# A change to a kernel

A Trainium2 kernel in raw Bass. Each change is traced through the code before it is run; then its result is given, and at the end why.

## The inputs

From the reference program:

~~~python
D_MODEL = 1024
BATCH = 1
SEQ = 256
DEPTH = 2
N_HEADS = 8
N_KV_HEADS = 2
HEAD_DIM = 64
Q_PER_KV = N_HEADS // N_KV_HEADS
ATTN_WIDTH = N_HEADS * HEAD_DIM
KV_WIDTH = N_KV_HEADS * HEAD_DIM
N_BRANCH = 3
CMP_LEN = 32
CMP_STRIDE = 16
CMP_HIDDEN = 128
SEL_LEN = 64
SEL_TOPK = 16
N_LOCAL_SEL = 2
WINDOW = 512
Q_BLOCK = 64
CONV_WIDTH = D_MODEL // 2
CONV_KERNEL = 31
MIX_WIDTH = ATTN_WIDTH + CONV_WIDTH
IN_WIDTH = ATTN_WIDTH + 6 * KV_WIDTH + N_HEADS * N_BRANCH + 2 * CONV_WIDTH
ROPE_THETA = 500000.0
ROPE_DIM = HEAD_DIM // 4
D_FF = 7 * D_MODEL // 2
N_EXPERTS = 8
TOP_K = 2
MOE_BLOCK = 128
EPS = 1e-6
MEM_LEN = 256
MLA_HEADS = 6
MLA_NOPE = 64
MLA_ROPE = 32
MLA_V = 64
MLA_Q_RANK = 256
MLA_KV_RANK = 128
ROPE_THETA_2 = 10000.0
DIFF_HEADS = 6
DIFF_HD = 32
MOBA_HEADS = 4
MOBA_HD = 64
MOBA_BLOCK = 256
MOBA_TOPK = 3
MOBA_Q_CHUNK = 32
Q_BLOCK_2 = 128
CROSS_HEADS = 4
CROSS_HD = D_MODEL // CROSS_HEADS
D_FF_2 = 4 * D_MODEL
NEG = -1e30
N_ALIBI = DIFF_HEADS + MOBA_HEADS
def setup_inputs(seed=0):
    out = dict(first_inputs(seed))
    for name, value in second_inputs(seed + 1).items():
        if name != "x":
            out[name + "_2"] = value
    return out
def setup_inputs(seed=0):
    import zlib
    import numpy as np
    out = dict(_drawn_inputs(seed))
    spreads = {}
    factors = {'q_norm_g': 4.873,
     'k_norm_g': 3.84,
     'cmp_pos_k': 6.464,
     'attn_norm_2': 4.487,
     'mla_q_norm_2': 8.0,
     'mla_kv_norm_2': 8.0,
     'diff_lambda_q1_2': 5.278,
     'diff_lambda_k1_2': 8.0,
     'diff_sub_norm_2': 7.083,
     'cross_norm_2': 8.0,
     'mem_norm_2': 8.0,
     'mlp_norm_2': 2.89,
     'final_norm_2': 2.845}
    for name, (base, spread) in spreads.items():
        noise = np.random.default_rng([zlib.crc32(name.encode()), seed]).standard_normal(out[name].shape)
        drawn = base * np.exp(spread * noise) if base else spread * noise
        out[name] = jnp.asarray(drawn.astype(out[name].dtype))
    for name, factor in factors.items():
        out[name] = (out[name] * factor).astype(out[name].dtype)
    return out
~~~

## The kernel

This version passes the check below. Parts that the changes do not touch are left out, as marked.

~~~python
from contextlib import ExitStack
import numpy as np
import concourse.bass as bass
from concourse import mybir
F32 = mybir.dt.float32
F32R = mybir.dt.float32r
I32 = mybir.dt.int32
U32 = mybir.dt.uint32
ALU = mybir.AluOpType
ACT = mybir.ActivationFunctionType
AX = mybir.AxisListType.X
P = 128
S = 256
T = S // P
# ... lines 15 to 23 left out
NCMP = (S - CMP_LEN) // CMP_STRIDE + 1
# ... lines 25 to 32 left out
J1 = F1 // 512
EXPERTS = 8
SLOTS = P
MLA_H, NOPE, MROPE, MLA_V, QR, KVR = 6, 64, 32, 64, 256, 128
# ... lines 37 to 44 left out
SPLITS = 3
AHEAD = SPLITS - 1
# ... lines 47 to 50 left out
MOE_PIECES = 6 * J1
MOE_HALVES = 4 * J1
# ... lines 53 to 58 left out
class Count:
    def __init__(self):
        self.raw = self.split = self.piece = self.half = self.lin = self.turn = self.mix = 0
        self.norm = self.seen = self.rs = self.pow = self.unit = self.pt = self.hid = self.down = self.ffn = self.misc = 0
def build(nc, a, out):
    ctx = ExitStack()
    with ctx:
        def sb(name, shape, dt=F32):
            return ctx.enter_context(nc.sbuf_tensor(name, shape, dt))
        def sem(name):
            return ctx.enter_context(nc.semaphore(name))
        PS = ctx.enter_context(nc.psum_tensor("PS", [P, 8, BANK], F32))
        ring = sb("ring", [P, RING, PIECE])
        Wh = sb("Wh", [P, SPLITS, PIECE], F32R)
        Wl = sb("Wl", [P, SPLITS, PIECE], F32R)
        X = sb("X", [P, T, D])
        H = sb("H", [P, T, D])
        HTh = sb("HTh", [P, KC, S], F32R)
        latent_at = nc.sbuf_base
        HTl = sb("HTl", [P, KC, S], F32R)
        lat = nc.alloc_sbuf_tensor_at("lat", [P, KC * S], F32, offset=latent_at)
        proj = sb("proj", [P, T, IN2])
        scr_at = nc.sbuf_base
        scr = sb("scr", [P, 6656])
        def over_scr(name, first, shape):
            return nc.alloc_sbuf_tensor_at(name, shape, F32R, offset=scr_at + 4 * first)
        SM = sb("SM", [P, 2, 4, S])
# ... lines 86 to 89 left out
        before = sb("before", [P, P])
        slot_no = sb("slot_no", [P, P])
        causal = sb("causal", [P, S])
        cmask = sb("cmask", [P, T, 16])
        cvalid = sb("cvalid", [P, T])
        dist = sb("dist", [P, T, S])
# ... lines 96 to 104 left out
        rowi = sb("rowi", [P, S], I32)
# ... lines 106 to 121 left out
        hid = sb("hid", [P, 2, 30])
# ... lines 123 to 136 left out
        QT = scr[:, 0:24 * S].rearrange("p (m s) -> p m s", s=S)
        CT = scr[:, 4096:4096 + CC * (S + TAPS - 1)].rearrange("p (c s) -> p c s", c=CC)
        Y = scr[:, 5248:5248 + CC * S].rearrange("p (c s) -> p c s", c=CC)
        SQ = scr[:, 4096:4096 + CC * S].rearrange("p (c s) -> p c s", c=CC)
        kblk = PT[:].rearrange("p a b c d -> p (a b c d)")[0:HD, 0:2 * CMP_LEN * 30].rearrange(
            "p (v l n) -> p v l n", v=2, l=CMP_LEN)
        QM = lat[:, 0:T * MLA_H * 96].rearrange("p (t h d) -> p t h d", t=T, h=MLA_H)
        CQT = lat[:, 1152:1152 + 3 * S].rearrange("p (k s) -> p k s", s=S)
        KVH = scr[:, 19 * S:19 * S + T * MLA_H * P].rearrange("p (t n) -> p t n", t=T)
        MEM = scr[:, 0:T * D].rearrange("p (t d) -> p t d", t=T)
        CQ = MEM
        CQT8 = scr[:, 2048:4096].rearrange("p (k s) -> p k s", s=S)
        CKT8 = scr[:, 4096:6144].rearrange("p (k s) -> p k s", s=S)
# ... lines 150 to 164 stand in the diff
        w_ld = [sem(f"w_ld{s}") for s in range(RING)]
        w_hi = sem("w_hi")
        w_lo = sem("w_lo")
        w_half = sem("w_half")
        lin_full = sem("lin_full")
        lin_out = sem("lin_out")
        turned = sem("turned")
        turn_out = sem("turn_out")
        pow_in = sem("pow_in")
# ... lines 174 to 188 left out
        hid_full = sem("hid_full")
        hid_act = sem("hid_act")
# ... lines 191 to 193 left out
        hid_T = sem("hid_T")
# ... lines 195 to 221 left out
        e_xh = sem("e_xh")
        e_xg = sem("e_xg")
        e_dt = sem("e_dt")
        e_dts = sem("e_dts")
        e_gu = sem("e_gu")
        e_act = sem("e_act")
        e_rows = sem("e_rows")
        e_tr = sem("e_tr")
        e_th = sem("e_th")
# ... lines 231 to 236 stand in the diff
        pool_seq = sem("pool_seq")
        out_st = sem("out_st")
        def col1(layer, name, n=1, off=0):
            c = layer * C1W + C1[name] + off
            return cols[:, c:c + n]
        def col2(layer, name, n=1, off=0):
            c = 2 * C1W + layer * C2W + C2[name] + off
            return cols[:, c:c + n]
        router_w = cols[:, 2 * (C1W + C2W):].rearrange("p (k e) -> p k e", e=EXPERTS)
        def raw_slot(r, k, n, rows=P):
            return ring[0:rows, r % RING, 0:k * n].rearrange("p (k n) -> p k n", k=k)
        def split_slot(i, k, n):
            return [w[:, i % SPLITS, 0:k * n].rearrange("p (k n) -> p k n", k=k) for w in (Wh, Wl)]
# ... lines 250 to 254 left out
        def tok(t):
            return slice(t * P, t * P + P)
        def nsa_units():
            out_ = []
            for br in range(3):
                for g in range(KV_HEADS):
                    for t in range(T):
                        heads = range(g * QPK, g * QPK + QPK)
                        if br == 0:
                            kl = NCMP
                            sc = [[(QT[0:HD, h, tok(t)], kcT[:, g, 0:NCMP])] for h in heads]
# ... lines 266 to 268 left out
                        else:
# ... lines 270 to 272 left out
                            sc = [[(QT[0:HD, h, tok(t)], QT[0:HD, kslot, 0:kl])] for h in heads]
                            val = [[proj[:, kb, v0:v0 + HD] for kb in range(t + 1)] for _ in heads]
                            bias = ("shared", causal[:, S - kl:])
# ... lines 276 to 278 left out
        def mla_units():
            out_ = []
            for h0, n in ((0, 4), (4, 2)):
                for t in range(T):
                    kl = (t + 1) * P
                    hs = range(h0, h0 + n)
                    sc = [[(QT[0:NOPE, h, tok(t)], QT[0:NOPE, 12 + h, 0:kl]),
                           (QT[0:MROPE, 6 + h, tok(t)], QT[0:MROPE, 18, 0:kl])] for h in hs]
                    val = [[KVH[:, kb, h * P + NOPE:h * P + P] for kb in range(t + 1)] for h in hs]
                    out_.append(unit(t, kl, sc, ("shared", causal[:, S - kl:]), 96 ** -0.5, val, MLA_V,
                                     ("plain", h0 * MLA_V)))
            return out_
        def diff_units():
            out_ = []
            for g in range(3):
                for t in range(T):
                    kl = (t + 1) * P
                    ms = range(4 * g, 4 * g + 4)
                    sc = [[(QT[0:DIFF_D, m, tok(t)], QT[0:DIFF_D, 12 + m, 0:kl])] for m in ms]
# ... lines 298 to 303 left out
        def moba_units():
            out_ = []
            for t in range(T):
                kl = (t + 1) * P
                sc = [[(QT[0:64, m, tok(t)], QT[0:64, 4 + m, 0:kl])] for m in range(MOBA_H)]
# ... lines 309 to 314 left out
        def cross_units():
            out_ = []
            for g in range(2):
                for t in range(T):
                    hs = (2 * g, 2 * g + 1)
                    sc = [[(CQT8[:, 2 * h + c, tok(t)], CKT8[:, 2 * h + c, :]) for c in range(2)] for h in hs]
                    val = [[proj[:, kb, D + h * CROSS_D:D + (h + 1) * CROSS_D] for kb in range(2)] for h in hs]
                    out_.append(unit(t, S, sc, None, CROSS_D ** -0.5, val, CROSS_D,
# ... lines 323 to 335 left out
        for c in range(0, CC, 2):
            t_conv.append(([proj[:, t, GLU_A0 + (c + i) * P:GLU_A0 + (c + i + 1) * P]
                            for i in range(2) for t in range(T)],
                           CT[:, c:c + 2, TAPS - 1:TAPS - 1 + S], None))
# ... lines 340 to 342 left out
        t_hid = [([hid_rows_sb[:, v, :] for v in range(2)], hid[:], None)]
# ... lines 344 to 362 left out
        def plan():
# ... lines 364 to 377 left out
            def ffn(chunks, parts):
                for j in range(chunks + 1):
                    if j < chunks:
                        for i in range(2 * parts):
                            last = i == 2 * parts - 1
                            split(PIECE, (hid_full, c.hid + 2 * (j + 1)) if last else None)
# ... lines 384 to 386 left out
                c.hid += 2 * chunks
                c.down += chunks
            for layer in range(LAYERS):
# ... lines 390 to 393 left out
                if layer == 0:
                    ffn(J1, 2)
# ... lines 396 to 405 left out
        expert = []
        for j in range(J1):
            expert += [(g, j, half) for g in range(2) for half in range(2)]
            if j >= 1:
                expert += [(2, j - 1, half) for half in range(2)]
        expert += [(2, J1 - 1, half) for half in range(2)]
        halves = np.cumsum([not (kind >= 1 and half == 1) for kind, j, half in expert]).tolist()
        assert len(expert) == MOE_PIECES and halves[-1] == MOE_HALVES
# ... lines 414 to 419 stand in the diff
            return 2 * parts * (j + 1) + 2 * max(j - 1, 0)
        block = ctx.enter_context(nc.Block())
        @block.sync
        def _(sp):
            c = Count()
            freed = range(0)
            users = []
            def load(src, k, n, rows=P):
# ... lines 428 to 444 left out
            def ffn(ws, wd, chunks):
                for j in range(chunks + 1):
                    if j < chunks:
# ... lines 448 to 459 left out
            sp.dma_start(rowi[:], a["positions_2"].to_broadcast([P, S])).then_inc(const_ld, 16)
            for layer in range(LAYERS):
# ... lines 462 to 471 left out
                if layer == 0:
                    ffn([a["ffn_w_gate"][0], a["ffn_w_up"][0]], a["ffn_w_down"][0], J1)
            base = len(users)
            c.lin += 2
            def moe_src(e, i):
                kind, j, half = expert[i]
                if kind < 2:
                    w3 = a["moe_w_gate"] if kind == 0 else a["moe_w_up"]
# ... lines 480 to 494 left out
            with sp.Fori(0, last) as it:
                e0 = sp.snap(it & 7)
                e1 = sp.snap((it + 1) & 7)
                for e, i in ((e0, 0), (e0, first_down), (e1, 0), (e1, first_down)):
                    sp.lower_ap_dma(moe_src(e, i))
                for i in range(RING, MOE_PIECES + RING):
                    done = sp.snap(it * MOE_PIECES + (i - RING + 1))
# ... lines 502 to 532 left out
            for t in range(T):
                sp.wait_ge(x_done, t + 1)
                sp.dma_start(out[0, tok(t), :], H[:, t, :]).then_inc(out_st, 16)
            sp.wait_ge(out_st, 16 * T)
        @block.gpsimd
        def _(pool):
# ... lines 539 to 567 left out
            pool.affine_select(out=causal[:, P:S], in_=causal[:, P:S], compare_op=ALU.is_ge, fill=MASKED,
# ... lines 569 to 588 left out
        def _(pe):
# ... lines 590 to 600 left out
            def product(out_, hi, lo, w, wcol, start, stop):
                high, low = (part[wcol] for part in w)
                pe.matmul(out_, hi, high, start=start, stop=False)
                pe.matmul(out_, hi, low, start=False, stop=False)
                return pe.matmul(out_, lo, high, start=False, stop=stop)
# ... lines 606 to 610 left out
            def linear(n, late=None, mid=None, after_tile=None):
                banks = [lin_bank() for _ in range(T)]
                for half in range(2):
# ... lines 614 to 616 left out
                    for t in range(T):
                        normed(half, t)
                        for i in range(HALF):
                            kc = half * HALF + i
                            mm = product(PS[:, banks[t], 0:n], HTh[:, kc, tok(t)], HTl[:, kc, tok(t)], w,
# ... lines 622 to 630 left out
            def linear_by_tile(n, between):
                banks = [lin_bank() for _ in range(T)]
                w = [None, None]
                for t in range(T):
                    for half in range(2):
# ... lines 636 to 638 left out
                        for i in range(HALF):
                            kc = half * HALF + i
                            mm = product(PS[:, banks[t], 0:n], HTh[:, kc, tok(t)], HTl[:, kc, tok(t)], w[half],
# ... lines 642 to 644 left out
                        elif t == 1:
# ... lines 646 to 695 left out
            def attention(units):
# ... lines 697 to 702 left out
                def scores(i):
# ... lines 704 to 706 left out
                    for m, pairs in enumerate(un["scores"]):
                        for k, (q, key) in enumerate(pairs):
                            mm = pe.matmul(PS[:, 2 * (u % 2) + m // 2, (m % 2) * S:(m % 2) * S + un["kl"]],
# ... lines 710 to 741 left out
                c.unit += len(units)
                c.pt = xs[-1]
                pe.wait_ge(o_out, c.unit)
            def ffn(chunks, gated, after_tile, turns):
                parts = 2 if gated else 1
                def hidden(j):
                    for g in range(parts):
                        for half in range(2):
                            w = split_slot(piece(), HALF, 512)
# ... lines 751 to 756 stand in the diff
                                    kc = half * HALF + i
                                    mm = product(PS[:, bank, :], HTh[:, kc, tok(t)], HTl[:, kc, tok(t)], w,
                                                 (slice(None), i), kc == 0, kc == KC - 1)
                                if g == parts - 1 and half == 1:
                                    mm.then_inc(hid_full, 1)
                                if (j, g, half, t) == (0, 0, 0, 0):
# ... lines 763 to 768 stand in the diff
                        bank = 2 * t + 1 if gated else 2 * t + j % 2
                        for i in range(4):
                            mm = pe.transpose(PS[:, bank, i * P:i * P + P], hm[:, t, i * P:i * P + P], ident[:])
# ... lines 772 to 777 stand in the diff
                                pe.wait_ge(hid_T, c.hid + 2 * j + t + 1)
# ... lines 779 to 785 stand in the diff
                def down_last(j):
                    w = [None, None]
                    for t in range(T):
                        pe.wait_ge(hid_T, c.hid + 2 * j + t + 1)
                        for half in range(2):
                            if t == 0:
                                w[half] = split_slot(piece(), 2, D)
# ... lines 793 to 799 stand in the diff
                            elif t == 1:
                                mm.then_inc(w_half if half == 0 else down_done, 1)
                                if half == 0 and turns:
                                    turn_tile(0)
                for j in range(chunks + 1):
                    if j < chunks:
# ... lines 806 to 813 stand in the diff
            def moe():
                bank = lin_bank()
                normed(1, 1)
                for t in range(T):
                    for kc in range(KC):
                        mm = product(PS[:, bank, t * 8:t * 8 + 8], HTh[:, kc, tok(t)], HTl[:, kc, tok(t)],
                                     (rw_hi, rw_lo), (slice(None), kc), kc == 0, kc == KC - 1)
                mm.then_inc(lin_full, 1)
                bank = lin_bank()
# ... lines 823 to 830 left out
                pe.wait_ge(routed, 1)
                steps = pe.value_load(nit[0:1, 0:1], min_val=EXPERTS, max_val=2 * EXPERTS)
                def gather():
                    for k in range(KC):
                        for t in range(T):
                            mm = pe.matmul(PS[:, 6 + k // 4, (k % 4) * P:(k % 4) * P + P],
                                           H[:, t, k * P:k * P + P], disp[:, t, :], start=(t == 0), stop=(t == T - 1))
                        if k % 4 == 3:
# ... lines 839 to 846 stand in the diff
                    at = [0]
                    def part():
                        at[0] += 1
                        pe.wait_ge(e_lo, it * MOE_PIECES + at[0])
                        return base + at[0] - 1
                    def gate_up(j, g):
                        for half in range(2):
                            w = split_slot(part(), HALF, 512)
                            for i in range(HALF):
                                kc = half * HALF + i
                                mm = product(PS[:, 2 * (j % 2) + g, :], xgh[:, kc, :], xgl[:, kc, :], w,
                                             (slice(None), i), kc == 0, kc == KC - 1)
                            mm.then_inc(e_gu if (g, half) == (1, 1) else e_half, 1)
                    def turn_rows(j):
                        pe.wait_ge(e_rows, it * J1 + (j + 1))
# ... lines 862 to 865 left out
                    def down(j):
                        pe.wait_ge(e_T, it * J1 + (j + 1))
                        for half in range(2):
                            w = split_slot(part(), 2, D)
                            for i in range(2):
                                k = 2 * half + i
                                for n in range(2):
                                    mm = product(PS[:, 4 + n, :], hmh[:, k, :], hml[:, k, :], w,
                                                 (slice(None), i, slice(n * 512, n * 512 + 512)),
                                                 j == 0 and k == 0, j == J1 - 1 and k == 3)
# ... lines 876 to 882 stand in the diff
                    for k in range(2, 4):
                        pe.wait_ge(e_acc, it * 4 + (k - 1))
                        combine(k)
                    for j in range(1, J1):
                        gate_up(j, 0)
                        turn_rows(j - 1)
                        if j == 1:
                            pe.wait_ge(e_acc, it * 4 + 3)
                            for t in range(T):
                                mm = pe.transpose(PS[:, 6, t * P:t * P + P], disp[:, t, :], ident[:])
                            mm.then_inc(e_dt, 1)
                        gate_up(j, 1)
                        down(j - 1)
                    turn_rows(J1 - 1)
                    pe.wait_ge(e_disp, it + 2)
                    pe.wait_ge(e_dts, it + 1)
# ... lines 899 to 905 stand in the diff
                        pe.wait_ge(e_acc, steps * 4 + (k - 1))
                    combine(k)
                pe.wait_ge(e_acc, steps * 4 + 4)
            pe.wait_ge(const_ok, CONST_OK)
            pe.wait_ge(const_ld, 16 * 6)
            pe.wait_ge(x_ld, 16)
            for half in range(2):
                turn_half(X, half)
            for layer in range(LAYERS):
# ... lines 915 to 928 left out
                for j in range(PE_TAPS):
                    mm = pe.matmul(PS[:, bank, 0:S], tap_matrix(j), CT[:, CC - 1, j:j + S], start=(j == 0),
# ... lines 931 to 945 left out
                for v in range(2):
                    for g in range(2):
                        mm = pe.matmul(PS[0:NCMP, bank, (2 * v + g) * HD:(2 * v + g + 1) * HD],
                                       hid[:, v, g * NCMP:(g + 1) * NCMP], cw2[:, layer, v, :], start=True, stop=True)
# ... lines 950 to 957 left out
                for k in range(CC):
                    mm = pe.matmul(PS[:, bank, 0:S], mean_w[:], Y[:, k, :], start=(k == 0), stop=(k == CC - 1))
# ... lines 960 to 963 left out
                for t in range(T):
                    for k in range(CC):
                        mm = pe.matmul(PS[:, bank, t:t + 1], SQ[:, k, tok(t)], mean_w[:, 0:1], start=(k == 0),
# ... lines 967 to 970 left out
                mm = pe.matmul(PS[:, bank, 0:S], ones[:], diag[:].rearrange("p t s -> p (t s)"), start=True, stop=True)
# ... lines 972 to 976 left out
                if layer == 0:
                    ffn(J1, True, lambda: (added(x0 + 2), turn_half(X, 1)), True)
# ... lines 979 to 982 left out
            for layer in range(LAYERS):
# ... lines 984 to 997 left out
                linear_plain(lambda kc, t: CQT[:, kc, tok(t)], 2, 576, 288)
                linear_plain(lambda kc, t: CQT[:, 2, tok(t)], 1, 768, 384)
# ... lines 1000 to 1025 left out
        def _(act):
            c = Count()
            past_moe = [False]
            def ahead():
                limit = len(raw_of) if past_moe[0] else before_moe
                while c.split < min(c.piece + AHEAD, limit):
# ... lines 1032 to 1034 left out
                    if i >= SPLITS and not before_moe <= i < before_moe + SPLITS:
                        act.wait_ge(*pe_done[i - SPLITS])
                    n = size_of[i]
                    act.activation(Wh[:, i % SPLITS, 0:n], ring[:, r % RING, 0:n], ACT.Copy).then_inc(w_hi, 1)
                    c.split += 1
            def norm(gains, blocks):
                for half, t in blocks:
                    c.norm += 1
                    act.wait_ge(norm_tr, c.norm)
                    for i in range(HALF):
                        k = half * HALF + i
                        ins = act.activation(HTh[:, k, tok(t)], PS[:, 2 * t + half, i * P:i * P + P], ACT.Copy,
# ... lines 1047 to 1116 left out
            def ffn(chunks, gated, gains=None):
                parts = 2 if gated else 1
                p0 = c.piece
                row_scale()
                for j in range(chunks):
                    c.piece = p0 + after_hidden(j, parts)
                    ahead()
                    for t in range(T):
                        q = c.hid + 2 * j + t
                        act.wait_ge(hid_full, q + 1)
                        if q >= 2:
                            act.wait_ge(hid_rows, q - 1)
# ... lines 1129 to 1141 stand in the diff
                c.piece = p0 + (2 * parts + 2) * chunks - 1
                ahead()
                if gains is not None:
                    norm(gains, BY_TILE[0:2])
                    c.piece += 1
                    ahead()
                    norm(gains, BY_TILE[2:4])
            def moe(gains):
                c.lin += 2
# ... lines 1151 to 1153 left out
                steps = act.value_load(nit[0:1, 0:1], min_val=EXPERTS, max_val=2 * EXPERTS)
                base, raw = c.piece, raw_of[-1 + before_moe] + 1
                act.wait_ge(*pe_done[before_moe - 1])
                def high_rows(first):
                    for h in range(2):
                        act.wait_ge(e_gath, first + h)
                        for i in range(HALF):
                            k = h * HALF + i
                            ins = act.activation(xgh[:, k, :], PS[:, 6 + h, i * P:i * P + P], ACT.Copy,
# ... lines 1163 to 1171 stand in the diff
                    at = [0]
                    def split_to(n):
# ... lines 1174 to 1187 stand in the diff
                                           ACT.Copy).then_inc(e_hi, 1)
                            at[0] += 1
                    def silu(j):
                        act.wait_ge(e_gu, it * J1 + (j + 1))
                        if j >= 2:
                            act.wait_ge(e_rows, it * J1 + (j - 1))
                        act.activation(sil[:, j % 2, :], PS[:, 2 * (j % 2), :], ACT.Silu).then_inc(e_act, 1)
                    def high_turned(j):
                        act.wait_ge(e_tr, it * J1 + (j + 1))
                        act.activation(hmh[:], PS[:, 2 * (j % 2), :].rearrange("p (k s) -> p k s", k=4),
                                       ACT.Copy).then_inc(e_th, 1)
                    split_to(AHEAD)
                    output(it)
                    split_to(at_gate_up(0) + AHEAD)
                    silu(0)
                    for j in range(1, J1):
                        split_to(6 * j + AHEAD)
                        high_turned(j - 1)
                        if j == 1:
                            act.wait_ge(e_dt, it + 1)
                            act.activation(dispT[:].rearrange("p t s -> p (t s)"), PS[:, 6, 0:2 * P],
                                           ACT.Copy).then_inc(e_dts, 1)
                        split_to(at_gate_up(j) + AHEAD)
                        silu(j)
                    split_to(MOE_PIECES)
                    high_turned(J1 - 1)
                    high_rows(it * 2 + 3)
                output(steps)
            for layer in range(LAYERS):
# ... lines 1217 to 1243 left out
                act.activation(Y[:, CC - 1, :], PS[:, 4 + (c.lin - 1) % 4, 0:S], ACT.Identity,
# ... lines 1245 to 1264 left out
                if layer == 0:
                    ffn(J1, True, col1(1, "attn", 8))
# ... lines 1267 to 1329 left out
        def _(dve):
# ... lines 1331 to 1340 left out
            def ahead():
                limit = len(raw_of) if past_moe[0] else before_moe
                while c.split < min(c.piece + AHEAD, limit):
# ... lines 1344 to 1346 left out
                    dve.tensor_tensor(Wl[:, i % SPLITS, 0:n], ring[:, r % RING, 0:n],
                                      Wh[:, i % SPLITS, 0:n].bitcast(F32), ALU.subtract).then_inc(w_lo, 1)
                    c.split += 1
            def low_scaled(dst, src, hi, gains, width):
                for k in range(HALF):
                    ins = dve.scalar_tensor_tensor(out=dst[:, k, :], in0=src[:, k * width:(k + 1) * width],
                                                   scalar=gains[:, k:k + 1], in1=hi[:, k, :].bitcast(F32),
                                                   op0=ALU.mult, op1=ALU.subtract)
                return ins
            def turn_mix(batches, batches_hi):
                for (_, lo, _), (_, hi, _) in zip(batches, batches_hi):
                    c.mix += 1
                    dve.wait_ge(mix_hi, c.mix)
                    dve.tensor_tensor(lo, PS[:, c.turn % 4, :].rearrange("p (m s) -> p m s", m=2),
                                      hi.bitcast(F32), ALU.subtract).then_inc(turn_out, 1)
# ... lines 1362 to 1378 left out
            def norm(gains, blocks):
                for half, t in blocks:
# ... lines 1381 to 1383 left out
                    low_scaled(HTl[:, ks, tok(t)], PS[:, 2 * t + half, :], HTh[:, ks, tok(t)], gains[:, ks],
# ... lines 1385 to 1408 left out
            def rotate(x1, x2, cos, sin, n, half, signal=None):
# ... lines 1410 to 1417 left out
                dve.tensor_tensor(x1, r[0], r[1], ALU.subtract)
# ... lines 1419 to 1423 left out
            def conv_ops(layer, k0, k1):
                for k in range(k0, k1):
                    j, ch = CONV_OPS[k]
                    src = CT[:, ch, j:j + S]
# ... lines 1428 to 1436 left out
            def attention(units, between=None):
# ... lines 1438 to 1441 left out
                def mask(i):
# ... lines 1443 to 1447 left out
                    raw = PS[:, 2 * (u % 2):2 * (u % 2) + 2, :].rearrange("p b (m s) -> p (b m) s", s=S)[:, 0:n, 0:kl]
# ... lines 1449 to 1451 left out
                    elif un["bias"][0] == "shared":
# ... lines 1453 to 1465 left out
                def end(i):
# ... lines 1467 to 1472 left out
                    kind = un["end"]
                    if kind[0] == "plain":
                        dst = H[:, t, kind[1]:kind[1] + n * dv].rearrange("p (m d) -> p m d", m=n)
                        dve.tensor_tensor(dst, o, bc4(cf, dv), ALU.mult).then_inc(o_out, 1)
                    elif kind[0] == "diff":
# ... lines 1478 to 1481 left out
                        dst = H[:, t, kind[1]:kind[1] + 128].rearrange("p (h d) -> p h d", h=2)
                        dve.tensor_tensor(dst, pair[:, :, 0, :], pair[:, :, 1, :], ALU.add).then_inc(o_out, 1)
                    else:
                        _, br, g = kind
# ... lines 1486 to 1506 left out
            def ffn(chunks, gated, gains=None):
                parts = 2 if gated else 1
                p0 = c.piece
                row_scale()
                for j in range(chunks):
                    c.piece = p0 + after_hidden(j, parts)
                    ahead()
                    for t in range(T):
                        q = c.hid + 2 * j + t
                        dve.wait_ge(hid_act, q + 1)
                        if q >= 2:
                            dve.wait_ge(hid_tr, q - 1)
                        if gated:
                            dve.scalar_tensor_tensor(out=hm[:, t, :], in0=PS[:, 2 * t + 1, :],
                                                     scalar=row_rs[:, 0, t:t + 1], in1=sil[:, t, :], op0=ALU.mult,
# ... lines 1522 to 1535 stand in the diff
                ahead()
                c.ffn += 1
                for t in range(T):
                    if t == 0:
                        dve.wait_ge(down_first, c.ffn)
                    else:
                        dve.wait_ge(down_done, c.down)
                    for half in range(2):
                        row = X[:, t, half * 512:half * 512 + 512]
                        dve.tensor_tensor(row, PS[:, down_bank(t, half, c.lin), :], row, ALU.add).then_inc(x_add, 1)
# ... lines 1546 to 1548 left out
                            ahead()
                        norm(gains, BY_TILE[2 * t:2 * t + 2])
                    dve.wait_ge(x_add, 4 * (c.ffn - 1) + 2 * t + 2)
                    for half in range(2):
                        ins = square(X, t, half)
                if gains is None:
                    c.piece += 1
                seq(ins)
                row_power(0)
# ... lines 1558 to 1566 stand in the diff
                    ins = dve.tensor_scalar(lg[:, t, :], PS[:, bank, t * 8:t * 8 + 8], row_rs[:, 0, t:t + 1], None,
                                            ALU.mult)
                ins.then_inc(lin_out, 1)
                dve.wait_ge(lin_out, c.lin)
                top = rt8[:, 4:6, 0:8]
                for t in range(T):
                    ins = dve.max(top[:, t, :], lg[:, t, :])
                seq(ins)
                for t in range(T):
# ... lines 1576 to 1585 left out
                dve.tensor_tensor(rt8[:, 7, 0:T], top[:, :, 1], top[:, :, 0], ALU.subtract).then_inc(gate_in, 1)
# ... lines 1587 to 1611 left out
                steps = dve.value_load(nit[0:1, 0:1], min_val=EXPERTS, max_val=2 * EXPERTS)
                gains = col1(layer, "ffn", 8)
                base, raw = c.piece, raw_of[before_moe - 1] + 1
                def dispatch(i):
                    for t in range(T):
                        ins = dve.tensor_scalar(disp[:, t, :], slot_no[:], rk[:, t, bass.ds(i, 1)], None, ALU.is_equal)
                    ins.then_inc(e_disp, 1)
                def low_rows(first):
                    for h in range(2):
# ... lines 1621 to 1626 stand in the diff
                    row = X[:, t, half * 512:half * 512 + 512]
                    dve.scalar_tensor_tensor(out=row, in0=PS[:, 6 + k % 2, :], scalar=gate[:, t, bass.ds(i, 1)],
                                             in1=row, op0=ALU.mult, op1=ALU.add).then_inc(e_acc, 1)
                dispatch(0)
                low_rows(1)
                with dve.Fori(0, steps) as it:
                    at = [0]
                    def split_to(n):
                        while at[0] < min(n, MOE_PIECES):
                            i = at[0]
                            dve.wait_ge(e_hi, it * MOE_PIECES + (i + 1))
                            dve.tensor_tensor(Wl[:, (base + i) % SPLITS, :], ring[:, (raw + i) % RING, :],
                                              Wh[:, (base + i) % SPLITS, :].bitcast(F32), ALU.subtract).then_inc(
                                e_lo, 1)
                            at[0] += 1
                    def hidden(j):
                        dve.wait_ge(e_act, it * J1 + (j + 1))
                        if j >= 2:
                            dve.wait_ge(e_tr, it * J1 + (j - 1))
                        dve.tensor_tensor(hm[:, j % 2, :], sil[:, j % 2, :], PS[:, 2 * (j % 2) + 1, :],
                                          ALU.mult).then_inc(e_rows, 1)
                    def low_turned(j):
# ... lines 1649 to 1654 stand in the diff
                    split_to(at_gate_up(0) + AHEAD)
                    hidden(0)
                    for k in range(2, 4):
                        accumulate(k, it)
                    for j in range(1, J1):
                        split_to(6 * j + AHEAD)
                        low_turned(j - 1)
                        split_to(at_gate_up(j) + AHEAD)
                        hidden(j)
                        if j == 3:
                            dve.wait_ge(e_dt, it + 1)
                            dispatch(it + 1)
# ... lines 1667 to 1672 stand in the diff
                past_moe[0] = True
            def angles():
                seq(dve.tensor_copy(rw_hi[:], router_w))
                dve.tensor_tensor(rw_lo[:], router_w, rw_hi[:].bitcast(F32), ALU.subtract)
                seq(dve.tensor_copy(posf[:, 0:5], posi[:, 0:5]))
                for t in range(T):
                    dve.tensor_scalar(ang[:, t * 8:t * 8 + 8], inv[:, 0:8], posf[:, t:t + 1], None, ALU.mult)
                    dve.tensor_scalar(ang[:, 24 + t * 16:40 + t * 16], inv[:, 8:24], posf[:, 2 + t:3 + t], None, ALU.mult)
                seq(dve.tensor_scalar(ang[:, 16:24], inv[:, 0:8], posf[:, 4:5], None, ALU.mult))
# ... lines 1682 to 1691 left out
                seq(dve.tensor_scalar(turns, turns, magic, None, ALU.subtract))
# ... lines 1693 to 1700 left out
                seq(dve.tensor_scalar(dist[:, 1, :], dist[:, 0, :], posf[:, 3:4], None, ALU.subtract))
                seq(dve.tensor_scalar(dist[:, 0, :], dist[:, 0, :], posf[:, 2:3], None, ALU.subtract))
                seq(dve.scalar_tensor_tensor(out=dist[:], in0=dist[:], scalar=-1.0, in1=dist[:], op0=ALU.mult,
                                             op1=ALU.max))
                dve.tensor_tensor(dist[:, 1, :], dist[:, 1, :], causal[:], ALU.subtract)
                seq(dve.tensor_tensor(dist[:, 0, 0:P], dist[:, 0, 0:P], causal[:, P:S], ALU.subtract))
# ... lines 1707 to 1717 left out
            for layer in range(LAYERS):
# ... lines 1719 to 1792 left out
                mean = PS[:, bank, 0:S].unsqueeze(1).to_broadcast([P, CC, S])
                dve.tensor_tensor(Y, Y, mean, ALU.subtract).then_inc(lin_out, 1)
# ... lines 1795 to 1804 left out
                dve.tensor_tensor(Y, Y, PS[:, bank, 0:S].unsqueeze(1).to_broadcast([P, CC, S]),
                                  ALU.mult).then_inc(lin_out, 1)
                ahead()
                for k in range(CC):
                    dve.wait_ge(mixT_hi, layer * CC + k + 1)
                    ins = dve.tensor_tensor(HTl[:, CC + k, :], Y[:, k, :], HTh[:, CC + k, :].bitcast(F32), ALU.subtract)
                ins.then_inc(mixT_ok, 1)
                add_out(col1(layer, "ffn", 8))
                if layer == 0:
                    ffn(J1, True, col1(1, "attn", 8))
# ... lines 1815 to 1819 left out
            for layer in range(LAYERS):
# ... lines 1821 to 1838 left out
                seq(dve.tensor_tensor(lam[:, 2:3], lam[:, 1:2], lam[:, 0:1], ALU.subtract))
# ... lines 1840 to 1846 left out
                parts = [(t, c0, n, 2 * t + i) for t in range(T) for i, (c0, n) in enumerate(((0, QR), (CKV0, KVR)))]
                junk = SM[:].rearrange("p a b c -> p (a b c)")
                for t, c0, n, o in parts:
# ... lines 1850 to 1853 left out
                for t, c0, n, o in parts:
# ... lines 1855 to 1917 left out
def kernel(**inputs):
# ... lines 1919 to 1947 left out
    aps = {k: nc.dram_tensor(f"in_{k}", v.shape, mybir.dt.from_np(v.dtype), kind="ExternalInput").ap()
           for k, v in arrays.items()}
    out = nc.dram_tensor("out_0", (1, S, D), F32, kind="ExternalOutput").ap()
# ... lines 1951 to 1953 left out
~~~

## The check

Each version is built for the chip and then run in the instruction-level simulator with its race detector on. The run must end, and the outputs must be finite and agree with the reference within bounds. A version can fail by a data race, a semaphore race, a deadlock, NaN or inf, wrong values, a read of memory that it has not written, or a refusal by the build. The simulator fills memory that was never written with NaN and refuses most reads of bytes that still belong to an earlier tile. The race detector takes semaphore waits and drains, with what follows from them, as order. Queue order serves between TensorE's matmuls and transposes, except in the row-tile case below; on another engine it does not order a compute instruction's write after an earlier compute instruction's read, whatever the distance. It also counts as data races, when nothing orders them, two engines on one PSUM bank and 32-partition quadrant, reads included; two matmuls from different row tiles of one tiling mode into one bank and quadrant; and two Pool instructions in which different Q7 cores both read or both write the same 16 partitions, the cores being counted from each operand's start partition. A wait on an engine's compute instruction covers its earlier compute instructions. Most reads of SBUF or PSUM bytes last written under another tensor's name are refused, padding included.

## Change 1, to the kernel above

~~~diff
--- before.py
+++ after.py
@@ -150,15 +150,16 @@
         projf = proj[:].rearrange("p t n -> p (t n)")
         sil = projf[:, 0:1024].rearrange("p (t n) -> p t n", t=T)
         hm = projf[:, 1024:2048].rearrange("p (t n) -> p t n", t=T)
-        hTh = over_scr("hTh", 1024, [P, 4, S])
-        hTl = over_scr("hTl", 2048, [P, 4, S])
-        ye = scr[:, 0:1024]
+        hTh = over_scr("hTh", 1024, [P, 2, 4, S])
+        hTl = over_scr("hTl", 3072, [P, 2, 4, S])
+        yeh = over_scr("yeh", 0, [P, 1024])
+        yel = over_scr("yel", 4608, [P, 1024])
         xgh = over_scr("xgh", 1024, [P, KC, P])
         xgl = over_scr("xgl", 2048, [P, KC, P])
         hmh = over_scr("hmh", 3072, [P, 4, P])
         hml = over_scr("hml", 3584, [P, 4, P])
         disp = scr[:, 4096:4352].rearrange("p (t s) -> p t s", t=T)
-        dispT = scr[:, 4352:4608].rearrange("p (t s) -> p t s", t=T)
+        dispT = over_scr("dispT", 4352, [P, T, P])
         const_ld = sem("const_ld")
         x_ld = sem("x_ld")
         const_ok = sem("const_ok")
@@ -231,6 +232,7 @@
         e_T = sem("e_T")
         e_down = sem("e_down")
         e_y = sem("e_y")
+        e_yl = sem("e_yl")
         e_comb = sem("e_comb")
         e_acc = sem("e_acc")
         dve_seq = sem("dve_seq")
@@ -414,6 +416,8 @@
         assert MOE_PIECES % RING == 0 and MOE_PIECES % SPLITS == 0
         def at_gate_up(j):
             return 6 * j + 2 if j else 4
+        def at_turn(j, parts, chunks):
+            return 1 if j == chunks - 1 else parts + 2 * (j >= 1)
         def down_bank(t, n, lin):
             return 4 + (2 * t + n + lin % 4 // 2 * 2) % 4
         def after_hidden(j, parts):
@@ -751,6 +755,8 @@
                             for t in range(T):
                                 bank = 2 * t + g if gated else 2 * t + j % 2
                                 normed(half, t)
+                                if gated and (g, half) == (0, 0) and j >= 1:
+                                    pe.wait_ge(hid_act, c.hid + 2 * (j - 1) + t + 1)
                                 if g == 1 and half == 0 and j >= 1:
                                     pe.wait_ge(hid_T, c.hid + 2 * (j - 1) + t + 1)
                                 for i in range(HALF):
@@ -763,6 +769,8 @@
                                     after_tile()
                             if not (g == parts - 1 and half == 1):
                                 mm.then_inc(w_half, 1)
+                            if j >= 1 and (g, half) == (0, parts - 1):
+                                turn_hidden(j - 1)
                 def turn_hidden(j):
                     for t in range(T):
                         pe.wait_ge(hid_rows, c.hid + 2 * j + t + 1)
@@ -772,6 +780,8 @@
                         mm.then_inc(hid_tr, 1)
                 def down(j):
                     for half in range(2):
+                        if half == 1 and j == chunks - 2:
+                            turn_hidden(chunks - 1)
                         w = split_slot(piece(), 2, D)
                         for t in range(T):
                             if half == 0:
@@ -779,7 +789,7 @@
                             for i in range(2):
                                 k = 2 * half + i
                                 for n in range(2):
-                                    mm = product(PS[:, down_bank(t, n, c.lin), :], hTh[:, k, tok(t)], hTl[:, k, tok(t)], w,
+                                    mm = product(PS[:, down_bank(t, n, c.lin), :], hTh[:, j % 2, k, tok(t)], hTl[:, j % 2, k, tok(t)], w,
                                                  (slice(None), i, slice(n * 512, n * 512 + 512)),
                                                  j == 0 and k == 0, j == chunks - 1 and k == 3)
                         mm.then_inc(w_half if half == 0 else down_done, 1)
@@ -793,7 +803,7 @@
                             for i in range(2):
                                 k = 2 * half + i
                                 for n in range(2):
-                                    mm = product(PS[:, down_bank(t, n, c.lin), :], hTh[:, k, tok(t)], hTl[:, k, tok(t)], w[half],
+                                    mm = product(PS[:, down_bank(t, n, c.lin), :], hTh[:, j % 2, k, tok(t)], hTl[:, j % 2, k, tok(t)], w[half],
                                                  (slice(None), i, slice(n * 512, n * 512 + 512)), False, k == 3)
                             if (t, half) == (0, 1):
                                 mm.then_inc(down_first, 1)
@@ -806,8 +816,6 @@
                         hidden(j)
                     if 1 <= j < chunks:
                         down(j - 1)
-                    if j < chunks:
-                        turn_hidden(j)
                 down_last(chunks - 1)
                 c.hid += 2 * chunks
                 c.down += chunks
@@ -839,8 +847,10 @@
                             mm.then_inc(e_gath, 1)
                 def combine(k):
                     t, half = divmod(k, 2)
-                    pe.matmul(PS[:, 6 + k % 2, :], dispT[:, t, :], ye[:, half * 512:half * 512 + 512],
-                              start=True, stop=True).then_inc(e_comb, 1)
+                    for part_, first in ((yeh, True), (yel, False)):
+                        mm = pe.matmul(PS[:, 6 + k % 2, :], dispT[:, t, :], part_[:, half * 512:half * 512 + 512],
+                                       start=first, stop=not first)
+                    mm.then_inc(e_comb, 1)
                 pe.wait_ge(e_disp, 1)
                 gather()
                 with pe.Fori(0, steps) as it:
@@ -876,7 +886,7 @@
                             mm.then_inc(e_half if half == 0 else e_down, 1)
                     pe.wait_ge(e_xg, it * 2 + 2)
                     gate_up(0, 0)
-                    pe.wait_ge(e_y, it * 2 + 2)
+                    pe.wait_ge(e_yl, it * 2 + 2)
                     for k in range(2):
                         combine(k)
                     gate_up(0, 1)
@@ -899,7 +909,7 @@
                     pe.wait_ge(e_acc, it * 4 + 4)
                     gather()
                     down(J1 - 1)
-                pe.wait_ge(e_y, steps * 2 + 2)
+                pe.wait_ge(e_yl, steps * 2 + 2)
                 pe.wait_ge(e_xg, steps * 2 + 2)
                 for k in range(4):
                     if k >= 2:
@@ -1129,13 +1139,12 @@
                         bank = 2 * t if gated else 2 * t + j % 2
                         act.activation(sil[:, t, :], PS[:, bank, :], ACT.Silu if gated else ACT.Relu,
                                        scale=row_rs[:, 0, t:t + 1]).then_inc(hid_act, 1)
-                    if j >= 1:
-                        c.piece += 2
+                    c.piece += at_turn(j, parts, chunks)
                     ahead()
                     for t in range(T):
                         act.wait_ge(hid_tr, c.hid + 2 * j + t + 1)
                         bank = 2 * t + 1 if gated else 2 * t + j % 2
-                        act.activation(hTh[:, :, tok(t)], PS[:, bank, :].rearrange("p (k s) -> p k s", k=4),
+                        act.activation(hTh[:, j % 2, :, tok(t)], PS[:, bank, :].rearrange("p (k s) -> p k s", k=4),
                                        ACT.Copy).then_inc(hid_hi, 1)
                 c.hid += 2 * chunks
                 c.down += chunks
@@ -1163,9 +1172,9 @@
                                                  scale=gains[:, k:k + 1])
                         ins.then_inc(e_xh, 1)
                 def output(i):
-                    act.wait_ge(e_down, i * J1 + 1)
+                    act.wait_ge(e_down, i * J1 + 2)
                     for half in range(2):
-                        act.activation(ye[:, half * 512:half * 512 + 512], PS[:, 4 + half, :],
+                        act.activation(yeh[:, half * 512:half * 512 + 512], PS[:, 4 + half, :],
                                        ACT.Copy).then_inc(e_y, 1)
                 high_rows(1)
                 with act.Fori(0, steps) as it:
@@ -1174,14 +1183,16 @@
                         while at[0] < min(n, MOE_PIECES):
                             i = at[0]
                             act.wait_ge(e_ld[(raw + i) % RING], it * (16 * (MOE_PIECES // RING)) + 16 * (i // RING + 1))
-                            if i < SPLITS - 1:
+                            if i == 0:
+                                act.wait_ge(e_down, it * J1 + 1)
+                            elif i < SPLITS - 1:
                                 act.wait_ge(e_half, it * MOE_HALVES + 1)
                             elif i == SPLITS - 1:
-                                act.wait_ge(e_down, it * J1 + 1)
+                                act.wait_ge(e_down, it * J1 + 2)
                             else:
                                 kind, j, half = expert[i - SPLITS]
                                 if kind and half:
-                                    act.wait_ge((e_gu, e_down)[kind - 1], it * J1 + (j + kind))
+                                    act.wait_ge((e_gu, e_down)[kind - 1], it * J1 + (j + (1, 3)[kind - 1]))
                                 else:
                                     act.wait_ge(e_half, it * MOE_HALVES + (1 + halves[i - SPLITS]))
                             act.activation(Wh[:, (base + i) % SPLITS, :], ring[:, (raw + i) % RING, :],
@@ -1522,14 +1533,13 @@
                                                      op1=ALU.mult).then_inc(hid_rows, 1)
                         else:
                             dve.tensor_tensor(hm[:, t, :], sil[:, t, :], sil[:, t, :], ALU.mult).then_inc(hid_rows, 1)
-                    if j >= 1:
-                        c.piece += 2
+                    c.piece += at_turn(j, parts, chunks)
                     ahead()
                     for t in range(T):
                         dve.wait_ge(hid_hi, c.hid + 2 * j + t + 1)
                         bank = 2 * t + 1 if gated else 2 * t + j % 2
-                        dve.tensor_tensor(hTl[:, :, tok(t)], PS[:, bank, :].rearrange("p (k s) -> p k s", k=4),
-                                          hTh[:, :, tok(t)].bitcast(F32), ALU.subtract).then_inc(hid_T, 1)
+                        dve.tensor_tensor(hTl[:, j % 2, :, tok(t)], PS[:, bank, :].rearrange("p (k s) -> p k s", k=4),
+                                          hTh[:, j % 2, :, tok(t)].bitcast(F32), ALU.subtract).then_inc(hid_T, 1)
                 c.hid += 2 * chunks
                 c.down += chunks
                 c.piece = p0 + (2 * parts + 2) * chunks - 1
@@ -1558,9 +1568,9 @@
             def moe(layer):
                 dve.memset(rk[:, :, 16:17], 1000.0).then_inc(e_half, 1)
                 dve.memset(gate[:, :, 0:1], 0.0)
-                dve.memset(dispT[:], 0.0)
+                dve.memset(dispT[:].bitcast(F32), 0.0)
                 assert c.lin % 4 == 2
-                dve.memset(PS[:, 4:6, :], 0.0).then_inc(e_down, 1)
+                dve.memset(PS[:, 4:6, :], 0.0).then_inc(e_down, 2)
                 bank = bank_of()
                 lg = rt8[:, 2:4, 0:8]
                 for t in range(T):
@@ -1621,6 +1631,12 @@
                         ks = slice(h * HALF, (h + 1) * HALF)
                         dve.wait_ge(e_xh, first + h)
                         low_scaled(xgl[:, ks, :], PS[:, 6 + h, :], xgh[:, ks, :], gains[:, ks], P).then_inc(e_xg, 1)
+                def output_low(i):
+                    for half in range(2):
+                        dve.wait_ge(e_y, i * 2 + (half + 1))
+                        dve.tensor_tensor(yel[:, half * 512:half * 512 + 512], PS[:, 4 + half, :],
+                                          yeh[:, half * 512:half * 512 + 512].bitcast(F32),
+                                          ALU.subtract).then_inc(e_yl, 1)
                 def accumulate(k, i):
                     t, half = divmod(k, 2)
                     dve.wait_ge(e_comb, i * 4 + (k + 1))
@@ -1649,6 +1665,8 @@
                         dve.wait_ge(e_th, it * J1 + (j + 1))
                         dve.tensor_tensor(hml[:], PS[:, 2 * (j % 2), :].rearrange("p (k s) -> p k s", k=4),
                                           hmh[:].bitcast(F32), ALU.subtract).then_inc(e_T, 1)
+                    split_to(AHEAD)
+                    output_low(it)
                     split_to(2 + AHEAD)
                     for k in range(2):
                         accumulate(k, it)
@@ -1667,6 +1685,7 @@
                     split_to(MOE_PIECES)
                     low_turned(J1 - 1)
                     low_rows(it * 2 + 3)
+                output_low(steps)
                 for k in range(4):
                     accumulate(k, steps)
                 dve.wait_ge(e_acc, steps * 4 + 4)
~~~

### Trace

1. The diff, in order.
   - SBUF views: hTh and hTl become two-deep. ye splits into yeh (words 0-1023 of scr) and yel (4608-5631), both F32R. dispT becomes its own F32R tensor.
   - New semaphore e_yl and new helper at_turn.
   - PE ffn: a hid_act wait before the gated gate. turn_hidden(j-1) moves inside hidden(j), and the last turn moves inside down(chunks-2). down and down_last index hTh by j % 2.
   - PE moe: combine becomes two matmuls, and its waits move from e_y to e_yl.
   - ACT: piece advance by at_turn, hTh index, output waits e_down +2 and writes yeh, split waits renumbered.
   - DVE: the same piece advance, hTl index, dispT memset bitcast, e_down memset now adds 2, output_low added.

2. Space, in words of scr. hTh is 1024-3071 and hTl is 3072-5119. In moe: yeh 0-1023, xgh 1024-2047, xgl 2048-3071, hmh 3072-3583, hml 3584-4095, disp 4096-4351, dispT 4352-4607, yel 4608-5631. None overlap, and 5632 is below 6656.

3. Does hTl now destroy something kept in scr between layers? It newly covers CT (4096-5239) up to word 5119, including CT's zero columns before TAPS-1. SQ is 4096-5119 and already overwrites every one of those columns in each NSA layer (channel 3's run is 4954-4983). The zeros must therefore be rewritten per layer. The line that does this, and the time it runs against layer 0's ffn, are left out. Y's PE reads of SQ precede hid_tr in PE order, so DVE's hTl writes follow them.

4. Gated PE order, chunk j=1: gate pieces 4,5 into banks 0 and 2; turn_hidden(0) into banks 1 and 3; up pieces 6,7 into banks 1 and 3; down(0).
   - Bank 2t was read by Silu of chunk 0. The removed turn used to imply that read was over; the new `pe.wait_ge(hid_act, c.hid + 2 * (j - 1) + t + 1)` replaces it, per t.
   - The transposes wait hid_rows, so DVE has read up from bank 2t+1.
   - up(1) waits hid_T, the last read of those transposes, since hid_T follows hid_hi.

5. Ungated order: hidden(j) writes bank 2t + j%2, and turn_hidden(j-1) comes after its half 0, in the other parity, so the open accumulation is in a different bank. Is bank parity j%2 free of chunk j-2? hidden(j) follows down(j-2), which waits hid_T(j-2). The transposes overwrite a bank that ACT read; hid_rows follows hid_act there. No pair on one bank is left open.

6. Does the last turn come exactly once? With chunks 7, hidden(1..6) turns 0..5 and down(5) turns 6 before half 1. down_last(6) then waits hid_T. With 8 chunks, turns 0..6 and then 7. Banks 4-7 stay open across the turn, but it touches only banks 0-3.

7. Splitting counts, gated. after_hidden gives 4, 8, 14, ..., 38.
   - j=0: at_turn 2 gives 6, and ahead() splits indices through 7. Index 7 needs piece 4 done, which needs hid_act(0), already issued by ACT. PE then consumes 4 and 5 and turns.
   - j=1: 8 + 4 = 12, namely down(0) 8,9 and gate 10,11.
   - j=5: 32 + 4 = 36; index 37 needs piece 34, a gate piece that waits only hid_act(5).
   - j=6: 38 + 1 = 39; index 40 needs piece 37, done. PE consumes 38 and turns, and the tail sets 41.

   No wait needs a later step of its own engine.

8. Splitting counts, ungated: after_hidden is 4j for j≥1. at_turn 3 gives 4j+3: down(j-1) 4j,4j+1 and the first half 4j+2. The highest split, 4j+4, needs 4j+1 done, which precedes the turn. The last chunk: 28 + 1 = 29, where index 30 needs 27. ACT and DVE use the same arithmetic, so this closes too.

9. hTh slot j%2: ACT writes after hid_tr(j). PE issued that after down(j-2), and a wait on PE covers earlier instructions. For chunk 6, slot 0 was read by down(4), and down(5), still running, reads slot 1. hm is rewritten after hid_tr(j-1), and sil after hid_rows, as the printed q-1 waits say.

10. e_down counts. After the memset it is 2, and after `it` iterations 2 + 7·it. Piece 0 replaces piece 39, which is (2,5,1). Its down signal brings e_down to 2 + 7(it-1) + 6 = 7·it + 1, exactly the new wait. Piece 1 replaces 40, (2,6,0), still on e_half. Piece 2 replaces 41: 7·it + 2. Inside an iteration down(j) gives 7·it + j + 3, matching `(1,3)[kind-1]`. output's +2 means all downs of the last expert.

11. Could the step of 2 be refused? The Trainium skill lists compute semaphores as incrementing by 1, without saying that a builder rejects another amount. The printed lines do not settle it; some risk remains. As values, the first PE increment depends on piece 0, which waits e_down≥1, so the order of the two writers is fixed.

12. output_low(it): ACT writes yeh and raises e_y; DVE then reads the same bank 4+half and yeh. ACT may be on bank 5 while DVE reads bank 4, which are different banks. PE's down(0) rewrites banks 4 and 5 only after `pe.wait_ge(e_yl, it * 2 + 2)`.
   - yel reuse: DVE waited e_comb for all four combines of the previous trip in accumulate.
   - yeh reuse: combines precede the downs whose e_down ACT awaits.

13. Could the inserted DVE block stall? DVE split_to(2) needs ACT's pieces 0 and 1, then e_y, which needs the previous down(6). That down's low pieces were all made by the previous split_to(MOE_PIECES). PE meanwhile runs gate_up(0,0) on pieces 0,1 and waits e_yl. ACT's pieces 2 and 3 come after output and need down(6) and piece 0. At the end, output(steps) and output_low(steps) give 2·steps + 2, as PE awaits.

14. combine: start on yeh, stop on yel, same bank 6+k%2, signal on the second matmul. Both operands are F32R. dispT holds 0/1 values, and hi plus residue restores the value as `product` does elsewhere. On trip 0 the banks, yeh, yel and dispT are all zero; the dispT memset precedes output_low on DVE, so e_yl covers it. `dispT[:].bitcast(F32)` keeps the name dispT. Whether the builder objects to an F32 memset feeding an F32R matmul is not shown.

15. Weighing: no printed line gives a race, stall or wrong value. The riskiest new access is the gate matmul overwriting bank 2t before the turn; the new hid_act wait closes it. Residual doubt lies in the unseen CT zeroing, the increment of 2 and the bitcast memset. The forecast is that the check will be met.

Verdict before the run: it passes the check (chance of passing: 77 in 100).

### Result

The version passed the check. It also gave the right result on a Trainium2 chip.

## Why change 1 passed

A near version failed with a data race:

~~~text
PsumBankConflict: PSUM bank conflict (core 0): Activation READ(PS) and the earlier PE WRITE(PS) both use PSUM bank 0, partitions 0-31, and nothing orders them: the earlier instruction is PE instruction #808 and engine Activation is only synchronized with PE instructions through #789.
Prior Instruction I-2021 :  PE Matmult out=[dt.float32@PS_set:[[4096, 128], [1, 512]]] in=[dt.float32r@Wh_set+1024:[[6144, 128], [1, 512]], dt.float32r@HTh_set+512:[[2048, 128], [1, 128]]] start_tensor_calc=False stop_tensor_calc=False tile_size=(128, 128) tile_position=(0, 0) 
[cut]
~~~

From that version to this one:

~~~diff
--- before.py
+++ after.py
@@ -756,4 +756,6 @@
                                 bank = 2 * t + g if gated else 2 * t + j % 2
                                 normed(half, t)
+                                if gated and (g, half) == (0, 0) and j >= 1:
+                                    pe.wait_ge(hid_act, c.hid + 2 * (j - 1) + t + 1)
                                 if g == 1 and half == 0 and j >= 1:
                                     pe.wait_ge(hid_T, c.hid + 2 * (j - 1) + t + 1)
~~~

The riskiest place is the gated ffn's gate product. Chunk j's gate writes bank 2t, which ACT reads with Silu for chunk j-1. Before the change, `turn_hidden(j)` came between chunks. Its wait on `hid_rows` implied that Silu was over, since DVE raises `hid_rows` after waiting `hid_act`. The change moves that turn after the gate's second half, so the implied order no longer covers the gate. The line that restores it is `pe.wait_ge(hid_act, c.hid + 2 * (j - 1) + t + 1)`, taken per t before the first gate matmul.

The near version differs only in lacking that condition and wait. Its message shows a PE matmul into bank 0, 512 columns wide, with operands `HTh_set+512` and `Wh_set+1024`. That fits a half-0 gate product at i = 2, t = 0. The Activation read in the pair is likely the previous chunk's Silu; the message does not name it.

The rule is in the message and the Trainium skill's PSUM page: two engines on one bank and quadrant need an order, and on trn2 the collision raises a hardware error. The near version was not run on a chip here. Up needs no such addition: it keeps its `hid_T` wait, and the transposes keep `hid_rows`.

The trace in hindsight. The forecast was right. Step 4 decided it: it saw that the removed turn used to imply the Silu read was over, and named the `hid_act` wait as the replacement. Recounted: piece counts of 6, 12, 36 and 39 reached after the `at_turn` advances of the gated ffn, and the `e_down` values 7·it + 1, 7·it + 2 and 7·it + j + 3. Step 3 rested on left-out lines for CT's zero columns. Steps 11 and 14 left open the increment of 2 and the memset through `bitcast(F32)`. The result settles all three for this kernel: the build accepted both forms and the values were right, on the chip too.

To carry over. When a block that waits is moved later past matmuls on the same queue, list which other engine's PSUM reads its waits had covered by implication, and look for a direct wait before the first matmul that now rewrites each bank.
